# A change to a kernel

A Trainium2 kernel in Tile. Each change is traced through the code before it is run; then its result is given, and at the end why.

## The inputs

From the reference program:

~~~python
D_MODEL = 1024
BATCH = 1
SEQ = 1024
DEPTH = 1
D_ATTN = D_MODEL // 2
HEAD_DIM_A = 64
N_HEADS_A = D_ATTN // HEAD_DIM_A
DILATED_PAIRS = ((128, 1), (512, 4), (2048, 16))
D_REC = D_MODEL - D_ATTN
HGRN_EXPAND = 128
N_HEADS_R = D_REC // HGRN_EXPAND
HEAD_DIM_R = D_REC // N_HEADS_R
HGRN_CHUNK = 32
D_FORGET = N_HEADS_R * HGRN_EXPAND
D_IN = 3 * D_ATTN + 2 * D_FORGET + 2 * D_REC
N_EXPERTS = 32
TOP_K = 4
D_FF = D_MODEL
SWIGLU_LIMIT = 7.0
SWIGLU_ALPHA = 1.702
MOE_BLOCK = 128
EPS = 1e-6
kernel_name = "hymba_style_dilated_attn_hgrn2_moe_block"
_drawn_inputs = setup_inputs
def setup_inputs(seed: int = 0) -> dict:
    key = jax.random.key(seed)
    ks = jax.random.split(key, 20)
    def nrm(k, shape, scale):
        return jax.random.normal(k, shape, jnp.float32) * scale
    return {
        "x": nrm(ks[0], (BATCH, SEQ, D_MODEL), 1.0),
        "c": nrm(ks[1], (BATCH, D_MODEL), 1.0),
        "w_ada": nrm(ks[2], (DEPTH, D_MODEL, 6 * D_MODEL), 0.5 * D_MODEL ** -0.5),
        "b_ada": nrm(ks[3], (DEPTH, 6 * D_MODEL), 0.02),
        "g_pre_mix": 1.0 + nrm(ks[4], (DEPTH, D_MODEL), 0.05),
        "g_post_mix": 1.0 + nrm(ks[5], (DEPTH, D_MODEL), 0.05),
        "w_in": nrm(ks[6], (DEPTH, D_MODEL, D_IN), D_MODEL ** -0.5),
        "attn_norm_w": 1.0 + nrm(ks[7], (DEPTH, D_ATTN), 0.05),
        "hgrn_lb": nrm(ks[8], (DEPTH + 1, D_FORGET), 0.5),
        "hgrn_norm_w": 1.0 + nrm(ks[9], (DEPTH, D_REC), 0.05),
        "w_out": nrm(ks[10], (DEPTH, D_MODEL, D_MODEL), D_MODEL ** -0.5),
        "g_pre_ffn": 1.0 + nrm(ks[11], (DEPTH, D_MODEL), 0.05),
        "g_post_ffn": 1.0 + nrm(ks[12], (DEPTH, D_MODEL), 0.05),
        "w_router": nrm(ks[13], (DEPTH, D_MODEL, N_EXPERTS), D_MODEL ** -0.5),
        "b_router": nrm(ks[14], (DEPTH, N_EXPERTS), 0.01),
        "w_gu": nrm(ks[15], (DEPTH, N_EXPERTS, D_MODEL, 2 * D_FF), D_MODEL ** -0.5),
        "b_gu": nrm(ks[16], (DEPTH, N_EXPERTS, 2 * D_FF), 0.02),
        "w_down": nrm(ks[17], (DEPTH, N_EXPERTS, D_FF, D_MODEL), D_FF ** -0.5),
        "b_down": nrm(ks[18], (DEPTH, N_EXPERTS, D_MODEL), 0.02),
    }
def setup_inputs(seed=0):
    import zlib
    import numpy as np
    out = dict(_drawn_inputs(seed))
    spreads = {}
    factors = {'hgrn_lb': 2.836,
     'hgrn_norm_w': 2.939,
     'g_post_ffn': 4.264,
     'b_router': 2.699,
     'b_gu': 8.0,
     'b_down': 8.0}
    for name, (base, spread) in spreads.items():
        noise = np.random.default_rng([zlib.crc32(name.encode()), seed]).standard_normal(out[name].shape)
        drawn = base * np.exp(spread * noise) if base else spread * noise
        out[name] = __import__('jax').numpy.asarray(drawn.astype(out[name].dtype))
    for name, factor in factors.items():
        out[name] = (out[name] * factor).astype(out[name].dtype)
    return out
~~~

## The kernel

This version passes the check below. Parts that the changes do not touch are left out, as marked.

~~~python
from contextlib import ExitStack
from itertools import chain
import numpy as np
import concourse.bass as bass
import concourse.tile as tile
from concourse import mybir
from concourse.bass import ds
from concourse._compat import with_exitstack
F32 = mybir.dt.float32
F32R = mybir.dt.float32r
BF = mybir.dt.bfloat16
I32 = mybir.dt.int32
# ... lines 13 to 17 left out
DRAM = bass.MemoryType.DRAM
T, D, E, K, FF = 1024, 1024, 32, 4, 1024
NT, KT = T // 128, D // 128
HK = KT // 2
TRASH = 128
# ... lines 23 to 29 stand in the diff
    pass
def consts(g, tc, cst, cm, wk):
    nc = tc.nc
    d = wk.tile([128, 128], F32, name="cdiff", tag="hf")
    nc.gpsimd.iota(d, pattern=[[1, 128]], base=0, channel_multiplier=-1,
                   allow_small_or_imprecise_dtypes=True)
    g.ident = cst.tile([128, 128], F32, name="ident")
# ... lines 37 to 41 left out
    g.fold64 = cst.tile([128, 64], F32, name="fold64")
# ... lines 43 to 47 left out
    g.before = cm.tile([128, 128], BF, name="before")
    nc.vector.tensor_scalar(g.before, d, 0.0, None, op0=OP.is_gt)
    g.ones = cm.tile([128, 128], BF, name="ones")
    nc.vector.memset(g.ones, 1.0)
    g.iota32 = cst.tile([128, 32], F32, name="iota32")
# ... lines 53 to 60 left out
    g.tok = cm.tile([128, NT], I32, name="tok")
    nc.gpsimd.iota(g.tok, pattern=[[128, NT]], base=0, channel_multiplier=1)
    g.ecol = cst.tile([64, 128], F32, name="ecol")
    g.ecol2 = cst.tile([64, 1], F32, name="ecol2")
    nc.gpsimd.iota(g.ecol2, pattern=[[0, 1]], base=0, channel_multiplier=1, allow_small_or_imprecise_dtypes=True)
    g.caps = cst.tile([64, E], F32, name="caps")
# ... lines 67 to 73 left out
    g.st8 = cst.tile([64, 8], F32, name="st8")
# ... lines 75 to 78 left out
def moe_setup(g, tc, cst, wk, dram):
    nc = tc.nc
    g.table = dram.tile([E * TROW, 2], I32, name="table")
    g.hrows = dram.tile([T + TRASH, D], F32, name="hrows")
    g.yacc = dram.tile([T + TRASH, D], F32, name="yacc")
# ... lines 84 to 86 left out
    nc.gpsimd.dma_start(g.yacc[T:T + TRASH, :], z)
    n = E * TROW // 128
    ti = wk.tile([128, n, 2], I32, name="tabinit", tag="pt")
# ... lines 90 to 93 left out
    nc.gpsimd.dma_start(g.table.rearrange("(p n) w -> p n w", p=128), ti)
    g.wr = cst.tile([128, KT, E], F32, name="wr")
    nc.gpsimd.dma_start(g.wr, g.w_router[0].rearrange("(k p) e -> p k e", p=128))
    g.br = cst.tile([128, E], F32, name="br")
    nc.gpsimd.dma_start(g.br, g.b_router.to_broadcast([128, E]))
    g.M = cst.tile([128, NT, E], BF, name="M")
    g.Msum = cst.tile([128, E], F32, name="Msum")
    g.Msb = cst.tile([128, E], BF, name="Msb")
# ... lines 102 to 104 left out
def moe_biases(g, tc, wp, wk):
    nc = tc.nc
    bg = wp.tile([64, 2 * FF], F32, name="bgraw", tag="raw")
    for s in range(2):
        ld = nc.sync.dma_start(bg[32 * s:32 * s + 32], g.b_gu[0])
        tc.add_manual_dep(ld.ins, g.gathered.name, SYNC, reason="the first rows come first")
    g.bg = wk.tile([64, 2 * FF], F32R, name="bgsplit", tag="bgs", bufs=1)
    nc.scalar.activation(g.bg, bg, AF.Copy)
    nc.vector.tensor_sub(g.bg[32:64], bg[32:64], g.bg[32:64].bitcast(F32))
def down_biases(g, tc, wk):
# ... lines 115 to 118 left out
    g.bd = wk.tile([96, D], F32R, name="bd", tag="wada")
    nc.vector.tensor_copy(g.bd, raw)
    nc.vector.tensor_sub(g.bd[64:96], raw[64:96], g.bd[64:96].bitcast(F32))
def router(g, tc, hT, sm, ps):
# ... lines 123 to 129 left out
    nc.scalar.activation(a4, p4[:, :128], AF.Copy)
# ... lines 131 to 133 left out
def router_consts(g, tc, cst, wk, sm, ps):
    nc = tc.nc
    rows = wk.tile([8, 128], F32, name="shfr", tag="oo")
    nc.sync.dma_start(rows, g.mod_d[3:4, :].rearrange("o (k p) -> (o k) p", p=128))
    pt = ps.tile([128, 512], F32, name="psf", tag="tp")
    nc.tensor.transpose(pt[:, :8], rows, g.ident[:8, :8])
    w = wk.tile([128, KT, 128], F32, name="shfw", tag="vt")
    nc.vector.tensor_copy(w, pt[:, :8, None].to_broadcast([128, KT, 128]))
    pl = router(g, tc, w, sm, ps)
    nc.vector.tensor_add(g.br, pl[:, :E], g.br)
def route_tile(g, tc, t, hT, r2, sm, wk, ps):
# ... lines 145 to 147 left out
    nc.vector.scalar_tensor_tensor(lg, pl[:, :E], r2, g.br, op0=OP.mult, op1=OP.add)
# ... lines 149 to 152 left out
    i4 = sm.tile([128, K], F32, name="i4")
    nc.vector.tensor_copy(i4, i8[:, :K])
    nm = sm.tile([128, 1], F32, name="nm")
    nc.vector.tensor_scalar_mul(nm, v8[:, 0:1], -1.0)
    ex = sm.tile([128, K], F32, name="ex")
    sx = sm.tile([128, 1], F32, name="sx")
    nc.scalar.activation(ex, v8[:, :K], AF.Exp, bias=nm, scale=1.0, accum_out=sx)
    oh = sm.tile([128, K, E], F32, name="oh")
    nc.vector.tensor_tensor(oh, g.iota32[:, None, :].to_broadcast([128, K, E]),
                            i4[:, :, None].to_broadcast([128, K, E]), OP.is_equal)
# ... lines 163 to 166 left out
    nc.tensor.matmul(pr[:, :E], g.before, g.M[:, t, :], start=True, stop=False)
    nc.tensor.matmul(pr[:, :E], g.ones, g.Msb, start=False, stop=True)
    nc.vector.tensor_add(g.Msum, g.Msum, m32)
    rs = sm.tile([128, 1], F32, name="rs")
# ... lines 171 to 187 stand in the diff
            in_=tk[:, k, :], in_offset=None)
        for o in g.scats:
            tc.declare_no_dep(st.ins, o, reason="each pair has its own row")
        g.scats.append(st.ins)
    nc.vector.tensor_copy(g.Msb, g.Msum)
# ... lines 193 to 199 stand in the diff
    g3 = sm.tile([128, 3, E], F32R, name="g3")
    nc.vector.tensor_copy(g3[:, 0], G)
    nc.vector.tensor_sub(g3[:, 1], G, g3[:, 0].bitcast(F32))
# ... lines 203 to 216 stand in the diff
    nc.tensor.matmul(pc[:, :E], g.ones, g.Msb, start=True, stop=True)
    key = sm.tile([128, E], F32, name="key")
    nc.vector.scalar_tensor_tensor(key, pc[:, :E], 32.0, g.rev32, op0=OP.mult, op1=OP.add)
    g.ids = cst.tile([128, E], F32, name="ids")
    g.idi = cst.tile([128, E], U32, name="idi")
    g.srt = cst.tile([128, E], F32, name="srt")
    for r in range(4):
        s = slice(8 * r, 8 * r + 8)
        nc.vector.max(g.srt[:, s], key)
        nc.vector.max_index(g.idi[:, s], g.srt[:, s], key)
        if r < 3:
            k2 = sm.tile([128, E], F32, name=f"key{r}")
            nc.vector.match_replace(k2, g.srt[:, s], key, -1.0)
            key = k2
    nc.vector.tensor_copy(g.ids, g.idi)
def split(g, tc, raw, wp):
# ... lines 233 to 235 left out
    nc.scalar.activation(wh, raw, AF.Copy)
# ... lines 237 to 244 left out
def transpose_split(g, tc, src, th, tl, k0, n, ps):
    nc = tc.nc
    pt = ps.tile([128, 512], F32, name="pts", tag="tp")
# ... lines 248 to 250 left out
    nc.scalar.activation(hv, pt[:, :n * 128], AF.Copy)
    nc.vector.tensor_sub(tl[:, k0:k0 + n, :].rearrange("p a b -> p (a b)"), pt[:, :n * 128], hv.bitcast(F32))
def load_gu(g, nc, raw, e, c, s):
    v = g.w_gu[0, ds(e, 1)].rearrange("o (k p) f -> (o p) k f", p=128)[:, s * HK:(s + 1) * HK]
    return [nc.sync.dma_start(raw[:, :, a * 256:(a + 1) * 256], v[:, :, a * FF + c * 256:a * FF + (c + 1) * 256])
            for a in range(2)]
def load_dn(g, nc, raw, e, c, s):
    v = g.w_down[0, ds(e, 1)].rearrange("o (k p) f -> (o p) k f", p=128)[:, s * HK:(s + 1) * HK]
# ... lines 259 to 271 left out
class Expert:
    def __init__(self, g, tc, k, pools):
        self.g, self.tc, self.k, self.n = g, tc, k, CAPS[k]
        self.wp, self.wk, self.sm, self.ps = pools
        self.blocks = [(o, min(128, self.n - o)) for o in range(0, self.n, 128)]
    def piece(self, load, c, s):
        raw = self.wp.tile([128, HK, 512], F32, name="raw", tag="raw")
        loads = load(self.g, self.tc.nc, raw, self.es, c, s)
        if self.g.pieces < 2:
            first = (self.g.scats[-1], self.g.gathered)[self.g.pieces]
            for x in loads:
                self.tc.add_manual_dep(x.ins, first.name, SYNC, reason="the first rows come first")
        self.g.pieces += 1
        return split(self.g, self.tc, raw, self.wp)
    def down_rows(self, c, side, m):
        nc = self.tc.nc
        nb = len(self.blocks)
        if c == 0:
            self.y = [self.wk.tile([128, D], F32, name="y", tag="row") for _ in range(nb)]
        p = []
        for j in range(nb):
            if j % 2 == 0:
                pp = self.ps.tile([128, 2, 512], F32, name="pd", tag="mm")
            p.append(pp[:, j % 2])
        for s in range(2):
            wh, wl = self.piece(load_dn, c, s)
            for j, (o, r) in enumerate(self.blocks):
# ... lines 299 to 303 left out
        for j, (o, r) in enumerate(self.blocks):
            nc.scalar.activation(self.y[j][:r, c * 512:(c + 1) * 512], p[j][:r], AF.Copy,
                                 scale=self.tab[:r, j, 1:2].bitcast(F32))
        if c == 1:
            scatter_rows(self, self.y)
class Few(Expert):
    def prep(self):
# ... lines 311 to 319 left out
        for hf in range(2):
            yield
            transpose_split(g, self.tc, xg[:, hf * 512:(hf + 1) * 512], self.xh, self.xl, 4 * hf, 4, self.ps)
    def gu(self, c, side):
# ... lines 324 to 333 left out
        def finish():
            yield
# ... lines 336 to 339 left out
class Half(Few):
    def prep(self):
# ... lines 342 to 348 left out
        yield
        pt = self.ps.tile([128, 512], F32, name="pxs", tag="tp")
# ... lines 351 to 353 left out
    def parts(self, dst, src):
        nc = self.tc.nc
        nc.scalar.activation(dst[:, :, 0], src, AF.Copy)
# ... lines 357 to 365 left out
    def gu(self, c, side):
# ... lines 367 to 377 left out
        nc.scalar.activation(ev, p, AF.Copy)
        def finish():
            yield
# ... lines 381 to 387 left out
    def down(self, c, side):
# ... lines 389 to 396 left out
        nc.scalar.activation(self.y[0][:, c * 512:(c + 1) * 512], p, AF.Copy, scale=self.tab[:, 0, 1:2].bitcast(F32))
        if c == 1:
            for o in (0, 64):
                scatter(self, self.tab[:64, 0, 0:1], self.y[0][o:o + 64])
class Many(Expert):
    def prep(self):
# ... lines 403 to 413 stand in the diff
                pt = self.ps.tile([128, 512], F32, name="pxb", tag="tp")
                for a in range(4):
                    k0 = (4 * hf + a) * 128
                    nc.tensor.transpose(pt[:, a * r:(a + 1) * r], xg[:r, k0:k0 + 128], g.ident[:r, :r])
                pv = pt[:, :4 * r].rearrange("p (a b) -> p a b", b=r)
                hv = self.x[:, 4 * hf:4 * hf + 4, 0, o:o + r]
                nc.scalar.activation(hv, pv, AF.Copy)
                nc.vector.tensor_sub(self.x[:, 4 * hf:4 * hf + 4, 1, o:o + r], pv, hv.bitcast(F32))
        yield
        pt = self.ps.tile([128, 512], F32, name="pbb", tag="tp")
        nc.tensor.transpose(pt[:, :16], br, g.ident[:16, :16])
        self.bias = self.sm.tile([128, 16], F32, name="bcol", bufs=2)
        nc.vector.tensor_copy(self.bias, pt[:, :16])
    def gemm(self, p, m, wh, wl, s, cols):
        nc, n = self.tc.nc, self.n
        hi, lo = [], []
        for i in range(HK):
            k = s * HK + i
            if self.two:
                hi.append((p[:, :2 * n], wh[:, i, cols], m[:, k].rearrange("p a b -> p (a b)")))
            else:
                hi.append((p[:, :n], wh[:, i, cols], m[:, k, 0]))
                hi.append((p[:, :n], wh[:, i, cols], m[:, k, 1]))
            lo.append((p[:, :n], wl[:, i, cols], m[:, k, 0]))
        seq = hi + lo if s == 0 else lo + hi
        for j, (o, w, x) in enumerate(seq):
            nc.tensor.matmul(o, w, x, start=s == 0 and j == 0, stop=s == 1 and j == len(seq) - 1,
                             skip_group_check=True)
    def gu(self, c, side):
        nc, g, n = self.tc.nc, self.g, self.n
        p = [self.ps.tile([128, 2, 512], F32, name="pgb", tag="mm") for _ in range(2)]
        for s in range(2):
            wh, wl = self.piece(load_gu, c, s)
            for t in range(2):
                for h in range(2):
                    c0 = h * 256 + t * 128
                    self.gemm(p[t][:, h], self.x, wh, wl, s, slice(c0, c0 + 128))
# ... lines 451 to 460 left out
        ft = slice(2 * c, 2 * c + 2)
# ... lines 462 to 466 left out
        nc.scalar.activation(self.a[:, ft, 0], sg, AF.Copy)
        nc.vector.tensor_sub(self.a[:, ft, 1], sg, self.a[:, ft, 0].bitcast(F32))
    def down(self, c, side):
# ... lines 470 to 475 left out
        for s in range(2):
            wh, wl = self.piece(load_dn, c, s)
            for t in range(4):
                self.gemm(p[t // 2][:, t % 2], self.a, wh, wl, s, slice(t * 128, (t + 1) * 128))
            side()
        yt = self.wk.tile([128, 4, n], F32, name="yt", tag="gl")
        for t in range(2):
            ts = slice(2 * t, 2 * t + 2)
            if self.two:
                nc.scalar.activation(yt[:, ts], p[t][:, :, n:2 * n], AF.Copy)
                nc.vector.tensor_add(yt[:, ts], yt[:, ts], p[t][:, :, :n])
            else:
                nc.scalar.activation(yt[:, ts], p[t][:, :, :n], AF.Copy)
        def finish():
            for j, (o, r) in enumerate(self.blocks):
                yield
# ... lines 492 to 494 left out
                nc.scalar.activation(self.y[j][:r, c * 512:(c + 1) * 512], pt[:r, :], AF.Copy,
                                     scale=self.tab[:r, j, 1:2].bitcast(F32))
            if c == 1:
                scatter_rows(self, self.y)
        return finish()
def get_table(b):
    nc, g = b.tc.nc, b.g
# ... lines 502 to 514 stand in the diff
    for j in range((b.n + 127) // 128):
        r = min(128, b.n - 128 * j)
        xg = b.wk.tile([128, D], F32, name="xg", tag="row")
        ga = nc.gpsimd.indirect_dma_start(
            out=xg[:r], out_offset=None, in_=g.hrows[:, :],
            in_offset=bass.IndirectOffsetOnAxis(ap=b.tab[:r, j, 0:1], axis=0))
        out.append(xg)
    g.gathered = ga.ins
    return out
def scatter(b, rows, y):
    b.tc.nc.gpsimd.indirect_dma_start(out=b.g.yacc[:, :], out_offset=bass.IndirectOffsetOnAxis(ap=rows, axis=0),
                                      in_=y, in_offset=None, compute_op=OP.add)
def scatter_rows(b, ys):
    for j, y in enumerate(ys):
        r = min(128, b.n - 128 * j)
        scatter(b, b.tab[:r, j, 0:1], y[:r])
class Side:
    def __init__(self):
        self.todo, self.now = [], 0
    def add(self, steps, wait=1):
        if steps is not None:
            next(steps, None)
            self.todo.append((steps, self.now + wait))
# ... lines 538 to 542 left out
    def step(self):
        if next(self.todo[0][0], self) is self:
            self.todo.pop(0)
    def until(self, steps):
        while any(x is steps for x, _ in self.todo):
            self.step()
def moe(g, tc, wp, wk, sm, ps):
    g.pieces, g.gathered = 0, None
    todo = [(Many if CAPS[k] > 128 else Few if CAPS[k] > 64 else Half)(g, tc, k, (wp, wk, sm, ps)) for k in ORDER]
# ... lines 552 to 559 left out
    for nxt in todo[1:] + [None]:
# ... lines 561 to 565 left out
        last = cur.gu(3, side)
        side.add(last)
# ... lines 568 to 570 left out
        side.until(last)
        side.add(cur.down(0, side))
        last = cur.down(1, side)
        side.add(last)
        if nxt:
            cur = nxt
    side.until(last)
# ... lines 578 to 591 left out
def rstd_sqrt(nc, sm, out, ssq, n, shape, name, bufs=None):
# ... lines 593 to 596 left out
    root = nc.scalar.activation(z, v, AF.Sqrt).ins
# ... lines 598 to 603 left out
def attn_bias(g, tc, cst, wk):
    nc = tc.nc
    g.bias = cst.tile([128, 448], F32, name="bias")
    d = wk.tile([128, 448], F32, name="bd0", tag="pwh")
    di = wk.tile([128, 448], I32, name="bdi", tag="pwh")
# ... lines 609 to 612 left out
    pi = wk.tile([128, 2], I32, name="bpi", tag="oo")
# ... lines 614 to 622 left out
    nc.vector.tensor_copy(di, d)
    acc = wk.tile([128, 448], F32, name="bda", tag="pwl")
    t1 = wk.tile([128, 448], I32, name="bdt", tag="pwl")
    t2 = wk.tile([128, 448], F32, name="bdu", tag="wada")
    nc.vector.tensor_scalar(acc, d, 128.0, None, op0=OP.is_le)
    for dil, win in ((4, 512.0), (16, 2048.0)):
        nc.vector.tensor_scalar(t1, di, dil - 1, None, op0=OP.bitwise_and)
        nc.vector.tensor_copy(t2, t1)
        nc.vector.tensor_scalar(t2, t2, 0.0, None, op0=OP.is_equal)
        if win < 1024:
            nc.vector.scalar_tensor_tensor(t2, d, win, t2, op0=OP.is_le, op1=OP.mult)
        nc.vector.tensor_add(acc, acc, t2)
    nc.vector.scalar_tensor_tensor(acc, d, 0.0, acc, op0=OP.is_ge, op1=OP.mult)
    nc.vector.tensor_scalar(t2, acc, 2.0, 8.0 * float(np.log(2.0)), op0=OP.is_equal, op1=OP.mult)
    nc.vector.tensor_scalar(d, acc, 3.0, 8.0 * float(np.log(3.0)), op0=OP.is_equal, op1=OP.mult)
    nc.vector.tensor_add(t2, t2, d)
    nc.vector.tensor_scalar(d, acc, 0.0, -8.0e30, op0=OP.is_equal, op1=OP.mult)
    nc.vector.tensor_add(g.bias, t2, d)
def ada(g, tc, cst, wk, sm, ps, dram):
# ... lines 642 to 644 left out
    cs = wk.tile([8, 128], F32, name="cs", tag="oo")
    nc.scalar.activation(cs, cr, AF.Sigmoid)
    nc.vector.tensor_mul(cs, cs, cr)
    pt = ps.tile([128, 512], F32, name="pct", tag="tp")
    nc.tensor.transpose(pt[:, :8], cs, g.ident[:8, :8])
    g.cT = cst.tile([128, 8], F32, name="cT")
    nc.vector.tensor_copy(g.cT, pt[:, :8])
    g.onec = cst.tile([128, 1], F32, name="onec")
    nc.vector.memset(g.onec, 1.0)
    g.mod_d = dram.tile([6, D], F32, name="mod_d")
def ada_group(g, tc, q, wk, sm, ps):
    nc = tc.nc
    for s in range(2):
        c0 = q * 2048 + s * 1024
        acc = wk.tile([128, 1024], F32, name="acc", tag="acc")
        for kt in range(KT):
            wt = wk.tile([128, 1024], F32, name="wada", tag="wada")
            ld = nc.sync.dma_start(wt, g.w_ada[0, kt * 128:(kt + 1) * 128, c0:c0 + 1024])
            if q + s + kt == 1:
                tc.add_manual_dep(ld.ins, g.root.name, SYNC, reason="DVE has time from here on")
# ... lines 665 to 669 left out
            yield
# ... lines 671 to 676 left out
        for j in range(2):
            r = slice(32 * j, 32 * j + 1)
# ... lines 679 to 681 left out
def ada_third(g, tc, w, wk, ps):
# ... lines 683 to 693 left out
    nc.scalar.activation(modr[:, :256], pa[:, :256], AF.Copy)
    nc.vector.tensor_copy(modr[:, 256:], pa[:, 256:])
    return modr
def ada_first(g, tc, w, cst, wk, sm, ps):
    nc = tc.nc
    modr = ada_third(g, tc, w, wk, ps)
    pt = ps.tile([128, 512], F32, name="pmt", tag="tp")
# ... lines 701 to 703 left out
    g.shm = cst.tile([128, 8], F32, name="shm")
    g.scm = cst.tile([128, 8], F32, name="scm")
# ... lines 706 to 708 left out
def load_x(g, tc, wk, hf):
    out = []
    for a in range(4):
# ... lines 712 to 714 left out
        out.append(x)
    return out
def turn_x(g, tc, xs, wk, sm, ps, early, evac):
    nc = tc.nc
    sq = sm.tile([128, 4], F32, name="xsq")
    for a, x in enumerate(xs):
        jk = wk.tile([128, D], F32, name="xjk", tag="vt" if a % 2 else "acc")
# ... lines 722 to 727 left out
    if early:
        for a, x in enumerate(xs):
            nc.scalar.activation(x, x, AF.Copy, scale=r[:, a:a + 1])
# ... lines 731 to 734 left out
    yield
    for kt in range(KT):
        pt = ps.tile([128, 512], F32, name="pht", tag=("tp", "s")[kt % 2])
        for a, x in enumerate(xs):
# ... lines 739 to 744 left out
def make_h(g, tc, cst, big, wk, sm, ps, between):
    nc = tc.nc
    x0 = load_x(g, tc, wk, 0)
    w = [big.tile([128, 4, 2048], F32, name=f"wada{i}", tag=t) for i, t in enumerate(("bh", "bl"))]
    for kt in range(KT):
        nc.sync.dma_start(w[kt // 4][:, kt % 4, :], g.w_ada[0, kt * 128:(kt + 1) * 128, 0:2048])
    def keep(kt, pt):
        if kt % 2:
            nc.scalar.activation(g.y[kt][:, :512], pt, AF.Copy)
# ... lines 754 to 758 left out
    g.first = proj_weights(g, tc, 16, wk)
    x1 = load_x(g, tc, wk, 1)
    ada_first(g, tc, w, cst, wk, sm, ps)
    g.hh = big.tile([128, KT, T], F32R, name="hh", tag="bh")
    g.hl = big.tile([128, KT, T], F32R, name="hl", tag="bl")
    def finish(kt, src, hf):
        hs = slice(hf * 512, (hf + 1) * 512)
# ... lines 766 to 770 left out
        if kt % 4 == 3 or (hf == 0 and kt % 4):
            nc.scalar.activation(g.hh[:, kt, hs], full, AF.Copy)
# ... lines 773 to 776 left out
    for kt in range(KT):
        finish(kt, g.y[kt][:, :512], 0)
        if kt == 7:
            next(late)
    for _ in late:
        pass
def vec_cols(g, tc, cst, wk, sm, ps):
    nc = tc.nc
    rows = wk.tile([24, 128], F32, name="vrows", tag="oo")
    nc.sync.dma_start(rows[0:8], g.g_pre_mix.rearrange("o (k p) -> (o k) p", p=128))
    nc.sync.dma_start(rows[8:12], g.attn_norm_w.rearrange("o (k p) -> (o k) p", p=128))
    nc.sync.dma_start(rows[12:16], g.hgrn_norm_w.rearrange("o (k p) -> (o k) p", p=128))
    nc.sync.dma_start(rows[16:24], g.hgrn_lb.rearrange("o (k p) -> (o k) p", p=128))
    pt = ps.tile([128, 512], F32, name="pvt", tag="tp")
    nc.tensor.transpose(pt[:, :24], rows, g.ident[:24, :24])
    v = cst.tile([128, 24], F32, name="vcols")
# ... lines 793 to 802 left out
    g.lb = cst.tile([128, 4], F32, name="lb")
    g.lb1 = cst.tile([128, 4], F32, name="lb1")
    nc.vector.tensor_mul(g.lb, e[:, 0], m)
    nc.vector.tensor_scalar(g.lb1, g.lb, -1.0, 1.0, op0=OP.mult, op1=OP.add)
def proj_weights(g, tc, fb, wk):
# ... lines 808 to 812 left out
    nc.scalar.activation(wh, raw, AF.Copy)
    nc.vector.tensor_sub(wl, raw, wh.bitcast(F32))
    return wh, wl
def proj(g, tc, fb, wk, ps, evac):
    nc = tc.nc
    early, g.first = g.first, None
    wh, wl = early or proj_weights(g, tc, fb, wk)
    for hf in range(2):
        p = ps.tile([128, 512], F32, name="pp", tag="mm")
        hs = slice(hf * 512, (hf + 1) * 512)
# ... lines 823 to 826 left out
        for n, (a, b, kt) in enumerate(order):
            nc.tensor.matmul(p, a[:, kt, :], b[:, kt, hs], start=n == 0, stop=n == 3 * KT - 1)
        evac(p, hf)
def tok_major(g, tc, src, dst, ps, eng):
    nc = tc.nc
    for hf in range(2):
        pt = ps.tile([128, 512], F32, name="ptm", tag="tp")
# ... lines 834 to 837 left out
        if eng == "act":
            nc.scalar.activation(d, pt, AF.Copy)
        else:
            nc.vector.tensor_copy(d, pt)
def hgrn_consts(g, tc, cst, wk):
    nc = tc.nc
    d = wk.tile([128, 128], F32, name="hdist", tag="vt")
    nc.gpsimd.iota(d, pattern=[[1, 128]], base=0, channel_multiplier=-1, allow_small_or_imprecise_dtypes=True)
    nc.vector.tensor_scalar(d, d, 0.0, None, op0=OP.is_ge)
    g.hmask = cst.tile([128, 128], mybir.dt.uint8, name="hmask")
    nc.vector.tensor_copy(g.hmask, d)
    g.at = []
    for i in range(2):
        z = cst.tile([128, 128], F32, name=f"at{i}")
        nc.vector.memset(z, 0.0)
        g.at.append(z)
def hgrn_unit(g, tc, r, wk, sm, ps):
    nc = tc.nc
    f = wk.tile([128, T], F32, name="hf_f", tag="pj")
    def ev_f(p, hf):
        hs = slice(hf * 512, (hf + 1) * 512)
        s = nc.scalar.activation(f[:, hs], p, AF.Sigmoid)
        tc.add_manual_dep(s.ins, g.xroot.name, NOSYNC, reason="table set")
# ... lines 861 to 873 left out
    kk = wk.tile([128, NT, 6, 32], F32, name="h_kk", tag="kk")
    def decay(c, n):
        return pc[:, :, c:c + 1, None].to_broadcast([128, NT, n, 32])
    nc.scalar.activation(kk[:, :, 0], f4[:, :, 0], AF.Copy)
    nc.vector.tensor_mul(kk[:, :, 1:2], f4[:, :, 0:1], decay(1, 1))
    nc.scalar.activation(kk[:, :, 2], f4[:, :, 1], AF.Copy)
    nc.vector.tensor_mul(kk[:, :, 3:5], kk[:, :, 1:3], decay(2, 2))
    nc.scalar.activation(kk[:, :, 5], f4[:, :, 2], AF.Copy)
    nc.vector.tensor_mul(f4[:, :, 0:3], kk[:, :, 3:6], decay(3, 3))
    G = sm.tile([128, NT, 4], F32, name="h_G")
    PB = sm.tile([128, NT], F32, name="h_PB")
# ... lines 885 to 887 left out
    kd = wk.tile([128, NT, 128], F32, name="h_kd", tag="pt")
# ... lines 889 to 891 left out
    def ev_q(p, hf):
        hs = slice(hf * 512, (hf + 1) * 512)
# ... lines 894 to 901 left out
    def ev_v(p, hf):
        nc.scalar.activation(vT[:, hf * 512:(hf + 1) * 512], p, AF.Copy)
    proj(g, tc, 20 + r, wk, ps, ev_v)
    v = wk.tile([128, NT, 128], F32, name="h_v", tag="vt")
    tok_major(g, tc, vT, v, ps, "act")
    y = g.y[4 + r]
    def ev_g(p, hf):
        hs = slice(hf * 512, (hf + 1) * 512)
# ... lines 910 to 912 left out
    o = wk.tile([128, NT, 128], F32, name="h_o", tag="pt")
    sq = sm.tile([128, NT], F32, name="h_sq")
    S = None
    for i in range(NT):
        isl = slice(i * 128, (i + 1) * 128)
        pa = ps.tile([128, 512], F32, name="pat", tag="tp")
        nc.tensor.matmul(pa[:, :128], ke[:, isl], q[:, isl], start=True, stop=True, skip_group_check=True)
        for c in range(1, 4):
            cs = slice(32 * c, 32 * c + 32)
            nc.tensor.matmul(pa[:32 * c, cs], kk[:, i, c * (c - 1) // 2:c * (c + 1) // 2],
                             q[:, i * 128 + 32 * c:i * 128 + 32 * c + 32], start=True, stop=True,
                             skip_group_check=True)
        at = g.at[i % 2]
        nc.vector.copy_predicated(at, g.hmask, pa[:, :128])
        po = ps.tile([128, 512], F32, name="po", tag="o")
        nc.tensor.matmul(po[:, :128], at, v[:, i, :], start=True, stop=i == 0)
        if i:
            nc.tensor.matmul(po[:, :128], qg[:, isl], S, start=False, stop=True)
# ... lines 931 to 937 stand in the diff
                nc.vector.tensor_copy(S1, pd[:, :128])
            S = S1
        nc.scalar.activation(o[:, i, :], po[:, :128], AF.Square, accum_out=sq[:, i:i + 1])
        nc.vector.tensor_copy(o[:, i, :], po[:, :128])
    rs = sm.tile([128, NT], F32, name="h_rs")
    g.root = rstd_sqrt(nc, sm, rs, sq, 128, [128, NT], "h_rv")
    nc.vector.tensor_mul(o, o, rs[:, :, None].to_broadcast([128, NT, 128]))
    for hf in range(2):
        pt = ps.tile([128, 512], F32, name="pyt", tag="tp")
        for a in range(4):
            nc.tensor.transpose(pt[:, a * 128:(a + 1) * 128], o[:, 4 * hf + a, :], g.ident)
        hs = slice(hf * 512, (hf + 1) * 512)
# ... lines 950 to 952 left out
def attn_unit(g, tc, u, wk, sm, ps):
    nc = tc.nc
    tl, last = [], []
    for w in range(3):
        x = wk.tile([128, T], F32, name=f"a_{w}", tag="pj")
        def ev(p, hf, x=x, w=w):
# ... lines 959 to 961 left out
            last.append(nc.scalar.activation(d, p, AF.Copy).ins)
        proj(g, tc, 4 * w + u, wk, ps, ev)
        tl.append(x)
    if u == 0:
        with tc.issue_after(last[0]):
            g.table_set = nc.scalar.preload_act_table_set("natural_log_exp_and_others").ins
        tc.add_manual_dep(g.table_set, g.root.name, NOSYNC, reason="table set")
    q, k, vT = tl
    v = wk.tile([128, NT, 128], F32, name="a_v", tag="vt")
    tok_major(g, tc, vT, v, ps, "act")
    far = wk.tile([128, 2, 4, 128], F32, name="a_far", tag="kk")
    for ch, m in ((0, 128), (1, 64)):
        pt = ps.tile([128, 512], F32, name="pfar", tag="tp")
# ... lines 975 to 977 left out
        nc.scalar.activation(far[:m, ch].rearrange("p r d -> p (r d)"), pt[:m], AF.Copy)
    y = g.y[u]
    for gr in range(4):
# ... lines 981 to 983 left out
        for hh in range(2):
            hs = slice(64 * hh, 64 * hh + 64)
# ... lines 986 to 989 left out
            for qi in range(2):
# ... lines 991 to 999 left out
                if fw:
                    for r in range(4):
                        rr = slice(32 * r, 32 * r + 32)
# ... lines 1003 to 1011 left out
                if u == 0:
                    tc.add_manual_dep(e.ins, g.table_set.name, NOSYNC, reason="table set")
# ... lines 1014 to 1018 left out
                nc.scalar.activation(pt_sb[:, s0:qi + 2, qi, :],
                                     pt[:, :nw].rearrange("p (a b) -> p a b", b=128), AF.Copy)
# ... lines 1021 to 1025 left out
            pts.append(pt_sb)
            next(g.side, None)
# ... lines 1028 to 1030 left out
        for s, qa, qb in near:
            for hh in range(2):
                hs = slice(64 * hh, 64 * hh + 64)
                nc.tensor.matmul(po[hs, qa * 128:qb * 128], v[:, j0 + s, hs], pts[hh][:, s, qa:qb, :],
                                 start=s == 1, stop=gr == 0 and s == 2, skip_group_check=True)
        for ch, m in fars:
            for r in range(4):
                for hh in range(2):
                    hs = slice(64 * hh, 64 * hh + 64)
# ... lines 1040 to 1050 left out
        on = wk.tile([128, 2, 2, 64], F32, name="a_on", tag="oo")
# ... lines 1052 to 1060 left out
        py = ps.tile([128, 512], F32, name="psY", tag="pa")
        for qi in range(2):
            nc.tensor.transpose(py[:, qi * 128:(qi + 1) * 128],
                                on[:, qi].rearrange("p h d -> p (h d)"), g.ident)
        nc.vector.tensor_scalar_mul(y[:, gr * 256:(gr + 1) * 256].rearrange("p (b a r) -> p b a r", b=2, r=4),
                                    by_residue(py[:, :256], 2), g.anw[:, u:u + 1])
# ... lines 1067 to 1080 left out
def wout_split(g, tc, big, wk):
    nc = tc.nc
    g.oh = big.tile([128, KT, D], F32R, name="woh", tag="bh")
    g.ol = big.tile([128, KT, D], F32R, name="wol", tag="bl")
    for kt in range(KT):
        raw = wk.tile([128, D], F32, name="oraw", tag="wraw")
        nc.sync.dma_start(raw, g.w_out[0, kt * 128:(kt + 1) * 128, :])
        nc.scalar.activation(g.oh[:, kt, :], raw, AF.Copy)
        nc.vector.tensor_sub(g.ol[:, kt, :], raw, g.oh[:, kt, :].bitcast(F32))
def mix_out_tile(g, tc, t, wk, sm, ps):
    nc = tc.nc
    tsl = slice(t * 128, (t + 1) * 128)
    ysp = wk.tile([128, 2, KT, 128], F32R, name="ysp", tag="pt", bufs=2)
    for kt in range(KT):
        nc.scalar.activation(ysp[:, 0, kt, :], g.y[kt][:, tsl], AF.Copy)
# ... lines 1096 to 1100 left out
    halves = [slice(hf * 512, (hf + 1) * 512) for hf in range(2)]
    for hf, cs in enumerate(halves):
        p = ps.tile([128, 512], F32, name="pwo", tag=("mm", "s")[t % 2])
        n = 0
        for a, b in ((0, g.oh), (1, g.oh), (0, g.ol)):
            for kt in range(KT):
                nc.tensor.matmul(p, ysp[:, a, kt, :], b[:, kt, cs], start=n == 0, stop=n == 3 * KT - 1)
                n += 1
# ... lines 1109 to 1114 stand in the diff
    rstd(nc, sm, r, s1, D, [128, 1], "o_v")
    sq2 = sm.tile([128, 2], F32, name="o_sq2", bufs=2)
    u = wk.tile([128, D], F32, name="o_u", tag="pj")
    hT = wk.tile([128, KT, 128], F32, name="rhT", tag="pj")
    for hf, cs in enumerate(halves):
        nc.vector.scalar_tensor_tensor(x[:, cs], y[:, cs], r, x[:, cs], op0=OP.mult, op1=OP.add)
        nc.vector.tensor_mul(u[:, cs], x[:, cs], g.scf[:, cs])
        jk = wk.tile([128, 512], F32, name="o_jk", tag="hf")
        nc.scalar.activation(jk, x[:, cs], AF.Square, accum_out=sq2[:, hf:hf + 1])
        pt = ps.tile([128, 512], F32, name="pt", tag="tp")
# ... lines 1125 to 1127 left out
        nc.scalar.activation(hT[:, 4 * hf:4 * hf + 4, :].rearrange("p a b -> p (a b)"), pt, AF.Copy)
    g.x1st.append(nc.sync.dma_start(g.out[0, tsl, :], x).ins)
    s2 = sm.tile([128, 1], F32, name="o_s2", bufs=2)
    nc.vector.tensor_add(s2, sq2[:, 0:1], sq2[:, 1:2])
    r2 = sm.tile([128, 1], F32, name="o_r2", bufs=2)
    rstd(nc, sm, r2, s2, D, [128, 1], "o_v2")
    yield
# ... lines 1135 to 1142 stand in the diff
    g.gf = wk.tile([128, D], F32, name="gf", tag="gl")
    t0 = wk.tile([128, D], F32, name="gf2", tag="gl")
    nc.sync.dma_start(g.gf, g.g_post_ffn.to_broadcast([128, D]))
    nc.sync.dma_start(t0, g.mod_d[5:6, :].to_broadcast([128, D]))
    nc.vector.tensor_mul(g.gf, g.gf, t0)
    one = sm.tile([128, 1], F32, name="f_one")
    nc.scalar.activation(one, g.last_y[:, 0:1], AF.Sqrt, scale=0.0)
def final(g, tc, wp, wk, sm):
    nc = tc.nc
    for t in range(0, NT, 2):
        ys = []
        sq = sm.tile([128, 2], F32, name="f_sq", bufs=2)
        for a in range(2):
            y = wp.tile([128, D], F32, name="fy", tag=("raw", "wh", "raw", "wl")[(t + a) % 4])
            nc.sync.dma_start(y, g.yacc[(t + a) * 128:(t + a + 1) * 128, :])
            jk = wk.tile([128, D], F32, name="fj", tag="row")
            nc.scalar.activation(jk, y, AF.Square, accum_out=sq[:, a:a + 1])
            ys.append(y)
# ... lines 1161 to 1170 left out
        for a, y in enumerate(ys):
            nc.vector.scalar_tensor_tensor(y, y, r[:, a:a + 1], g.gf, op0=OP.mult, op1=OP.mult)
            st = nc.gpsimd.dma_start(g.out[0, (t + a) * 128:(t + a + 1) * 128, :], y, accum_op=OP.add)
            tc.add_manual_dep(st.ins, g.x1st[t + a].name, SYNC, reason="the sum's other part")
def overflow_lists(g, tc, sm, ps):
# ... lines 1176 to 1184 left out
    nb = sm.tile([64, E], F32, name="v_nb")
    nc.vector.tensor_reduce(nb, cm, AX.X, OP.add)
    one = sm.tile([64, E], F32, name="v_one")
    nc.vector.memset(one, 1.0)
    inc = sm.tile([64, E], F32, name="v_inc")
    nc.vector.tensor_tensor_scan(inc, one, nb, 0.0, op0=OP.mult, op1=OP.add)
    g.nov = sm.tile([1, 1], I32, name="nov")
# ... lines 1192 to 1200 left out
    nc.vector.tensor_sub(row, nb, inc)
# ... lines 1202 to 1209 left out
    g.lst = sm.tile([1, 2, 64], I32, name="ovlist")
# ... lines 1211 to 1213 left out
        nc.vector.tensor_copy(g.lst[:, a, :], p[0:1, :64])
def overflow(g, tc, wp, wk, sm, ps):
    nc = tc.nc
    n = nc.values_load(g.nov[0:1, 0:1], min_val=0, max_val=64)
# ... lines 1218 to 1224 stand in the diff
            out=xg, out_offset=None, in_=g.hrows[:, :],
            in_offset=bass.IndirectOffsetOnAxis(ap=tab[:, 0, 0:1], axis=0))
        def turn(src, dst, k0, m):
            pt = ps.tile([128, 512], F32, name="ptv", tag="tp")
            for a in range(m):
# ... lines 1230 to 1232 left out
        for hf in range(2):
            turn(xg[:, hf * 512:(hf + 1) * 512], xt, 4 * hf, 4)
        bias = wp.tile([1, 2 * FF], F32, name="bias1", tag="raw")
        nc.sync.dma_start(bias, g.b_gu[0, ds(es, 1)])
        one = sm.tile([1, 128], F32, name="one1")
        nc.vector.memset(one, 1.0)
        at = wk.tile([128, KT, 128], F32, name="avt", tag="ah")
        y = wk.tile([128, D], F32, name="yv", tag="row")
        for c in range(4):
            p = ps.tile([128, 512], F32, name="pgv", tag="mm")
            nc.tensor.matmul(p, one, bias.rearrange("p (s f) -> p s f", s=2)[:, :, c * 256:(c + 1) * 256],
                             start=True, stop=False)
            for s in range(2):
                raw = wp.tile([128, HK, 512], F32, name="raw", tag="raw")
                load_gu(g, nc, raw, es, c, s)
# ... lines 1248 to 1252 left out
        for c in range(2):
            p = ps.tile([128, 512], F32, name="pdv", tag="mm")
            for s in range(2):
                raw = wp.tile([128, HK, 512], F32, name="raw", tag="raw")
                load_dn(g, nc, raw, es, c, s)
# ... lines 1258 to 1260 left out
            nc.scalar.activation(y[:, c * 512:(c + 1) * 512], p, AF.Copy, scale=tab[:, 0, 1:2].bitcast(F32))
        nc.gpsimd.indirect_dma_start(
            out=g.yacc[:, :], out_offset=bass.IndirectOffsetOnAxis(ap=tab[:, 0, 0:1], axis=0),
# ... lines 1264 to 1266 left out
        self.pool, self.bufs = pool, bufs
    def tile(self, shape, dtype, name=None, tag=None, bufs=None):
        bufs = bufs or self.bufs.get(tag)
        kw = {} if bufs is None else {"bufs": bufs}
        return self.pool.tile(shape, dtype, name=name, tag=tag, **kw)
@with_exitstack
def layer(ctx: ExitStack, tc: tile.TileContext, args):
    g = Ctx()
# ... lines 1275 to 1280 stand in the diff
                  {"mm": 2, "s": 2, "tp": 2, "o": 1, "pa": 1})
        big = mx.enter_context(tc.tile_pool(name="big", bufs=1))
        yp = mx.enter_context(tc.tile_pool(name="yp", bufs=1))
        wk = Pool(mx.enter_context(tc.tile_pool(name="wk", bufs=1)),
                  {"pj": 5, "w": 3, "vt": 1, "pt": 2, "wraw": 2, "wada": 1, "acc": 1, "oo": 2, "kk": 1, "pwh": 2, "pwl": 2, "hf": 1})
        cm = mx.enter_context(tc.tile_pool(name="cm", bufs=1))
        sm = mx.enter_context(tc.tile_pool(name="sm", bufs=1))
        consts(g, tc, cst, cm, wk)
# ... lines 1289 to 1300 left out
        for u in range(NHA):
            attn_unit(g, tc, u, wk, sm, ps)
        for _ in g.side:
            pass
        wout_split(g, tc, big, wk)
# ... lines 1306 to 1320 stand in the diff
              {"row": 6, "xh": 1, "xl": 1, "ah": 1, "al": 1, "xb": 1, "ab": 1, "gl": 2, "sg": 1,
               "gm": 1, "sga": 1, "lc": 1, "act": 1})
    sm = ctx.enter_context(tc.tile_pool(name="sm2", bufs=1))
    moe(g, tc, wp, wk, sm, ps)
    overflow(g, tc, wp, wk, sm, ps)
    final_load(g, tc, wk, sm)
    final(g, tc, wp, wk, sm)
_INS = ["x", "c", "w_ada", "b_ada", "g_pre_mix", "g_post_mix", "w_in", "attn_norm_w", "hgrn_lb", "hgrn_norm_w",
        "w_out", "g_pre_ffn", "g_post_ffn", "w_router", "b_router", "w_gu", "b_gu", "w_down", "b_down"]
# ... lines 1330 to 1344 left out
~~~

## The check

Each version is built for the chip and then run in the instruction-level simulator with its race detector on. The run must end, and the outputs must be finite and agree with the reference within bounds. A version can fail by a data race, a semaphore race, a deadlock, NaN or inf, wrong values, a read of memory that it has not written, or a refusal by the build. The simulator fills memory that was never written with NaN and refuses most reads of bytes that still belong to an earlier tile. Tile gives a tile its slot at its first write; tiles of one tag take their slots in the order in which the code first writes them, while other ready work may be reordered; a deadlock over slots is found when the kernel is built.

## Change 1, to the kernel above

~~~diff
--- before.py
+++ after.py
@@ -23,7 +23,7 @@
 TROW = T + 128
 CAPS = [352, 288, 256, 240, 224, 208, 200, 192, 180, 176, 164, 160, 152, 148, 144, 136] + [128] * 14 + [64] * 2
 ROWS = 192
-ORDER = [k for i, j in enumerate([31, 30, *range(16, 30)]) for k in (i, j)]
+ORDER = [1, 30, 0, 31, 2, 16, 3, 17, 4, 18, 5, 19, 6, 20, 7, 21, 8, 22, 9, 23, 10, 24, 11, 25, 12, 26, 13, 27, 14, 28, 15, 29]
 SYNC = mybir.DependencyInfo(mybir.DependencyClass.Sync, mybir.DependencyReason.DATA)
 NOSYNC = mybir.DependencyInfo(mybir.DependencyClass.NoSync, mybir.DependencyReason.DATA)
 class Ctx:
@@ -171,17 +171,17 @@
     nc.vector.reciprocal(rs, sx)
     gate = sm.tile([128, K], F32, name="gate")
     nc.vector.tensor_scalar_mul(gate, ex, rs)
-    tk = sm.tile([128, K, 2], I32, name="tk", bufs=2)
+    tk = sm.tile([128, K, 2], I32, name="tk", bufs=8)
     nc.vector.tensor_copy(tk[:, :, 0], g.tok[:, t:t + 1].to_broadcast([128, K]))
-    nc.vector.tensor_copy(tk[:, :, 1].bitcast(F32), gate)
+    g.routed = [nc.vector.tensor_copy(tk[:, :, 1].bitcast(F32), gate).ins]
     re = sm.tile([128, E], F32, name="re")
     nc.vector.tensor_add(re, pr[:, :E], g.eoff)
-    tmp = sm.tile([128, K, E], F32, name="tmp")
+    tmp = sm.tile([128, K, E], F32, name="tmp", tag="s512", bufs=3)
     nc.vector.tensor_mul(tmp, oh, re[:, None, :].to_broadcast([128, K, E]))
     df = sm.tile([128, K], F32, name="df")
     nc.vector.tensor_reduce(df, tmp, AX.X, OP.add)
-    di = sm.tile([128, K], I32, name="di", bufs=2)
-    g.routed = nc.vector.tensor_copy(di, df).ins
+    di = sm.tile([128, K], I32, name="di", bufs=8)
+    g.routed.append(nc.vector.tensor_copy(di, df).ins)
     for k in range(K):
         st = nc.gpsimd.indirect_dma_start(
             out=g.table[:, :], out_offset=bass.IndirectOffsetOnAxis(ap=di[:, k:k + 1], axis=0),
@@ -193,7 +193,7 @@
     return oh, gate
 def y_init(g, tc, t, oh, gate, sm, wk, ps):
     nc = tc.nc
-    t2 = sm.tile([128, K, E], F32, name="tmp2")
+    t2 = sm.tile([128, K, E], F32, name="tmp2", tag="s512", bufs=3)
     nc.vector.tensor_mul(t2, oh, gate[:, :, None].to_broadcast([128, K, E]))
     G = sm.tile([128, E], F32, name="G")
     nc.vector.tensor_reduce(G, t2.rearrange("p k e -> p e k"), AX.X, OP.add)
@@ -203,14 +203,15 @@
     nc.vector.tensor_copy(g3[:, 2], G)
     pt = ps.tile([128, 512], F32, name="pgt", tag="pa")
     nc.tensor.transpose(pt[:96, :128], g3.rearrange("p a e -> p (a e)").bitcast(F32), g.ident)
-    gt = sm.tile([96, 128], F32R, name="gt")
+    gt = sm.tile([96, 128], F32R, name="gt", tag="s512", bufs=3)
     nc.vector.tensor_copy(gt, pt[:96, :128])
-    yi = wk.tile([128, D], F32, name="yi", tag="vt")
     for hf in range(2):
+        cs = slice(hf * 512, (hf + 1) * 512)
         py = ps.tile([128, 512], F32, name="py", tag="pa")
-        nc.tensor.matmul(py, gt, g.bd[:, hf * 512:(hf + 1) * 512], start=True, stop=True)
-        nc.scalar.activation(yi[:, hf * 512:(hf + 1) * 512], py, AF.Copy)
-    nc.scalar.dma_start(g.yacc[t * 128:(t + 1) * 128, :], yi)
+        nc.tensor.matmul(py, gt, g.bd[:, cs], start=True, stop=True)
+        yi = g.cst.tile([128, 512], F32, name="yil") if t == NT - 1 else wk.tile([128, 512], F32, name="yi", tag="hf")
+        nc.scalar.activation(yi, py, AF.Copy)
+        nc.scalar.dma_start(g.yacc[t * 128:(t + 1) * 128, cs], yi)
 def sort_experts(g, tc, cst, sm, ps):
     nc = tc.nc
     pc = ps.tile([128, 512], F32, name="pc", tag="o")
@@ -403,11 +404,11 @@
         nc, g, n = self.tc.nc, self.g, self.n
         self.two = 2 * n <= 512
         get_table(self)
-        br = self.sm.tile([16, 128], F32, name="br", bufs=1)
-        nc.gpsimd.dma_start(br, g.b_gu[0, ds(self.eg, 1)].rearrange("o (a f) -> (o a) f", f=128))
         self.x = self.wk.tile([128, KT, 2, n], F32R, name="xb", tag="xb")
         self.a = self.wk.tile([128, KT, 2, n], F32R, name="ab", tag="ab")
         rows = gather_rows(self)
+        br = self.sm.tile([16, 128], F32, name="br", bufs=1)
+        nc.gpsimd.dma_start(br, g.b_gu[0, ds(self.eg, 1)].rearrange("o (a f) -> (o a) f", f=128))
         for hf in range(2):
             for (o, r), xg in zip(self.blocks, rows):
                 yield
@@ -502,13 +503,14 @@
     nb = (b.n + 127) // 128
     b.es = nc.sync.value_load(g.idi[0:1, b.k:b.k + 1], min_val=0, max_val=E - 1)
     b.eg = nc.gpsimd.value_load(g.idi[0:1, b.k:b.k + 1], min_val=0, max_val=E - 1)
-    b.tab = b.sm.tile([128, 3, 2], I32, name="tab", bufs=3)
-    rows = g.table.rearrange("(e b p) w -> e p b w", e=E, p=128)[ds(b.eg, 1), :, :nb, :]
+    b.tab = g.cst.tile([128, 3, 2], I32, name="tab", bufs=3)
+    q, e = (nc.gpsimd, b.eg) if g.gathered else (nc.sync, b.es)
+    rows = g.table.rearrange("(e b p) w -> e p b w", e=E, p=128)[ds(e, 1), :, :nb, :]
     n = min(128, b.n)
     for o in range(0, 128, n):
-        ld = nc.gpsimd.dma_start(b.tab[o:o + n, :nb, :], rows[:, :n].rearrange("o p b w -> (o p) b w"))
-    if g.gathered:
-        b.tc.add_manual_dep(ld.ins, g.gathered.name, NOSYNC, reason="one expert's rows after the other's")
+        ld = q.dma_start(b.tab[o:o + n, :nb, :], rows[:, :n].rearrange("o p b w -> (o p) b w"))
+        if g.gathered:
+            b.tc.add_manual_dep(ld.ins, g.gathered.name, NOSYNC, reason="one expert's rows after the other's")
 def gather_rows(b):
     nc, g = b.tc.nc, b.g
     out = []
@@ -931,7 +933,7 @@
         if i < NT - 1:
             pd = ps.tile([128, 512], F32, name="pdl", tag="s")
             nc.tensor.matmul(pd[:, :128], kd[:, i, :], v[:, i, :], start=True, stop=True)
-            S1 = sm.tile([128, 128], F32, name="h_S", bufs=3)
+            S1 = sm.tile([128, 128], F32, name="h_S", tag="s512", bufs=3)
             if i:
                 nc.vector.scalar_tensor_tensor(S1, S, PB[:, i:i + 1], pd[:, :128], op0=OP.mult, op1=OP.add)
             else:
@@ -1109,6 +1111,7 @@
         jk = wk.tile([128, 512], F32, name="o_jk", tag="hf")
         nc.scalar.activation(jk, p, AF.Square, accum_out=sq[:, hf:hf + 1])
         nc.vector.tensor_mul(y[:, cs], p, g.gm[:, cs])
+    yield
     s1 = sm.tile([128, 1], F32, name="o_s1", bufs=2)
     nc.vector.tensor_add(s1, sq[:, 0:1], sq[:, 1:2])
     r = sm.tile([128, 1], F32, name="o_r", bufs=2)
@@ -1135,8 +1138,10 @@
     route = route_tile(g, tc, t, hT, r2, sm, wk, ps)
     h2 = nc.vector.scalar_tensor_tensor(u, u, r2, g.shf, op0=OP.mult, op1=OP.add)
     if t == NT - 1:
-        tc.add_manual_dep(h2.ins, g.routed.name, NOSYNC, reason="the last routes come first")
+        for r in g.routed:
+            tc.add_manual_dep(h2.ins, r.name, NOSYNC, reason="the last routes come first")
     nc.sync.dma_start(g.hrows[tsl, :], u)
+    yield
     y_init(g, tc, t, *route, sm, wk, ps)
 def final_load(g, tc, wk, sm):
     nc = tc.nc
@@ -1218,7 +1223,7 @@
     with tc.For_i(0, n, 1) as i:
         es = nc.sync.value_load(g.lst[0:1, 0, ds(i, 1)], min_val=0, max_val=E - 1)
         rg = nc.gpsimd.value_load(g.lst[0:1, 1, ds(i, 1)], min_val=0, max_val=E * TROW - 128)
-        tab = sm.tile([128, 3, 2], I32, name="tab", bufs=3)
+        tab = g.cst.tile([128, 3, 2], I32, name="tab", bufs=3)
         nc.gpsimd.dma_start(tab[:, 0, :], g.table[ds(rg, 128), :])
         xg = wk.tile([128, D], F32, name="xg", tag="row")
         nc.gpsimd.indirect_dma_start(
@@ -1275,6 +1280,7 @@
     for n, a in args.items():
         setattr(g, n, a)
     cst = ctx.enter_context(tc.tile_pool(name="cst", bufs=1))
+    g.cst = cst
     dram = ctx.enter_context(tc.tile_pool(name="dram", bufs=1, space=DRAM))
     with ExitStack() as mx:
         ps = Pool(mx.enter_context(tc.tile_pool(name="ps", bufs=1, space=PSUM)),
@@ -1306,15 +1312,12 @@
         bcast_rows(g, tc, wk)
         down_biases(g, tc, wk)
         router_consts(g, tc, cm, wk, sm, ps)
-        before = []
-        for t in range(NT):
-            rows = mix_out_tile(g, tc, t, wk, sm, ps)
-            next(rows)
-            before.append(rows)
-            if t:
-                next(before.pop(0), None)
-        next(before.pop(0), None)
-        sort_experts(g, tc, cst, sm, ps)
+        rows = [mix_out_tile(g, tc, t, wk, sm, ps) for t in range(NT)]
+        for k, t in [('A', 0), ('B', 0), ('A', 1), ('R', 0), ('B', 1), ('A', 2), ('R', 1), ('Y', 0), ('B', 2), ('A', 3), ('R', 2), ('Y', 1), ('B', 3), ('A', 4), ('R', 3), ('Y', 2), ('B', 4), ('A', 5), ('R', 4), ('Y', 3), ('B', 5), ('A', 6), ('R', 5), ('Y', 4), ('B', 6), ('A', 7), ('R', 6), ('Y', 5), ('B', 7), ('R', 7), ('S', 0), ('Y', 6), ('Y', 7)]:
+            if k == "S":
+                sort_experts(g, tc, cst, sm, ps)
+            else:
+                next(rows[t], None)
     ps = Pool(ctx.enter_context(tc.tile_pool(name="ps2", bufs=1, space=PSUM)), {"mm": 3, "tp": 2})
     wp = Pool(ctx.enter_context(tc.tile_pool(name="wp", bufs=1)), {"raw": 4, "wh": 3, "wl": 3})
     wk = Pool(ctx.enter_context(tc.tile_pool(name="wk2", bufs=1)),
~~~

### Trace

1. Hunks in order.
- `ORDER`: a literal list; sets which `CAPS[k]` and class runs at each position.
- `route_tile`: `tk`, `di` go to `bufs=8`; `tmp` joins tag `s512` (3 slots); `g.routed` becomes a list.
- `y_init`: `t2`, `gt` join `s512`; `yi` becomes two `[128, 512]` tiles, tag `hf` (1 slot), or `yil` in `cst` for t = 7; two stores into `g.yacc`.
- `Many.prep`: the `br` load moves behind `gather_rows`.
- `get_table`: `tab` moves to `g.cst`; the first expert loads on `nc.sync` with `b.es`; the NOSYNC edge goes on every load.
- `hgrn_unit`: `S1` joins `s512`.
- `mix_out_tile`: two new `yield`s, giving stages A, B, R, Y.
- `overflow`: `tab` moves to `g.cst`, inside `For_i`.
- `layer`: `g.cst = cst`; a fixed stage list; `sort_experts` moves ahead of Y6 and Y7.

2. `ORDER`: 1, 30, 0, 31, then pairs (2, 16) up to (15, 29). Indices 0 to 31 occur once each. The first expert has n = 288: class `Many`, `two` is false since 576 > 512, nb = 3, blocks 128, 128, 32. `tab[:, :3, :]` fits `[128, 3, 2]`, and `TROW` = 1152 holds 9 blocks. Tag `row` has 6 slots; the neighbours 1/30, 30/0, 0/31 need 3 y plus 1 xg, or 1 y plus 3 xg, plus three y of a finishing expert at most. The driver lines in `moe` are left out, so the overlap cannot be counted exactly.

3. Stage list. A generator has three `yield`s, so four `next` calls run it out. Tile 0: A0, B0, R0, Y0. Tile 4: A4, B4, R4, Y4. Tile 7: A7, B7, R7, Y7. Every tile gets four calls, so each `y_init` runs. R stages run 0 to 7 in order, which keeps `g.Msum`, `g.Msb` and `g.x1st` in tile order. S follows R7, whose `tensor_copy(g.Msb, g.Msum)` writes what `sort_experts` reads.

4. Does `oh` survive from R to Y? `oh = sm.tile([128, K, E], F32, name="oh")` has no `bufs`, and the pool is `tc.tile_pool(name="sm", bufs=1)`. One slot serves all eight `oh` tiles. `gate = sm.tile([128, K], F32, name="gate")` is the same. The hunk raises `tk` and `di` to 8 and leaves these two alone.
- Before the change R and Y were one stage: `oh`(t) was read by `tensor_mul(t2, oh, gate...)` before `oh`(t+1) was traced.
- Now the trace is R0, B1, A2, R1, Y0. `oh`(0) is written in R0 and last read in Y0. `oh`(1) is written in R1, traced before Y0, and needs the only slot.
- The write of `oh`(1) therefore waits for the release of `oh`(0), which needs the `t2`(0) multiply. Both are VectorE instructions. This closes only if the scheduler can place the `t2`(0) multiply ahead of R1's `oh` write. Ready work may be reordered, so the question is whether `t2`(0) can get its slot.

5. Tag `s512`. After the `h_S` tiles, first writes in code order are: `tmp`(0) in R0, `tmp`(1) in R1, `t2`(0) and `gt`(0) in Y0, `tmp`(2) in R2, `t2`(1), `gt`(1), and so on to `tmp`(7), `t2`(6), `gt`(6), `t2`(7), `gt`(7). Each is 512 bytes per partition (4 × 32 × 4; 128 × 4), so the sizes agree and three slots are enough by count.
Tiles of one tag are first written in the order the code writes them. So `t2`(0) is first written after `tmp`(1). Then:
- `tensor_mul(tmp, oh, re...)` of R1 reads `oh`(1);
- `oh`(1) needs the slot of `oh`(0);
- `oh`(0) is released after `tensor_mul(t2, oh, gate...)` of Y0;
- that multiply is the first write of `t2`(0), which stands behind `tmp`(1) in the tag.
This is a cycle: `tmp`(1) → `oh`(1) → release of `oh`(0) → `t2`(0) → `tmp`(1). Free slots in `s512` do not break it, because the order of first writes is what binds. With the former separate tags `tmp` and `tmp2`, `t2`(0) could have been moved ahead; the shared tag removes that way out. The same cycle recurs at R2/Y1 up to R7/Y6.

6. Does any printed line close it? The `Pool` wrapper with per-tag counts is applied to `ps` and `wk`; `sm` is the plain pool with `bufs=1`. The `oh` line is printed without `bufs`, and the diff does not touch it. `y_init(g, tc, t, *route, ...)` takes the very tiles returned by `return oh, gate`, with no copy made in R. `gate`(1) also waits on `t2`(0), which adds a second blocked write without being needed for the cycle. Nothing printed breaks the loop.

7. `S1` in `s512`: S(i) is read while S(i+1) is written, two live of three slots; all are released before R0.

8. Tag `hf`, one slot: order around Y0 is `o_jk` of A2, `yi`(0, 0), `yi`(0, 1), `o_jk` of B2. Each `yi` is written by ScalarE from `py` and freed by its store; `py` on `pa` has one slot and alternates matmul and copy. This serialises, and has no cycle of its own. `yil` has one slot for two tiles: the second copy waits for the first store, which depends only on the first copy. The halves `cs` cover columns 0:512 and 512:1024 of each 128 rows, so `g.yacc` is written in full.

9. PSUM `pa` holds `pgt` and `py`; the tags used by `router` and `pr` are left out. The allocations of `x`, `y` and `sq` in `mix_out_tile` are left out too; `pj` (5 slots) holds `u` and `hT` from B(t) to R(t), and B(t+1) follows R(t) in the list.

10. `get_table` on `nc.sync`: `g.gathered` is None for the first expert, so `e = b.es`, loaded by `nc.sync.value_load`, matches the issuing engine; I32 to I32 needs no cast. It reads `g.table`, a DRAM pool tile written by the scatters; `declare_no_dep` is declared among scatters only, so the load keeps its edges to them. For `Half`, both loads now carry the edge. `br` is written before its transpose, which comes later in `prep`.

11. `tab` in `cst` from `overflow` shares the tag with the experts' tiles as it did in `sm2`: 3 × 24 bytes before padding. Growth in `cst` is 2 KiB for `yil`, against three 512-byte tags merged away in `sm`; the total cannot be formed from the printed lines.

12. Weighing. The slot cycle of step 5 follows from printed lines, holds on every schedule, and is met at build time before any simulation. An SBUF shortage from `yil` is possible and unproven, and ranks below. The remaining risk to this forecast is a scheduler that frees `t2`(0) from the tag order. The build is expected to report a deadlock between `oh` and `s512` at R1/Y0.

Verdict before the run: it deadlocks (chance of passing: 12 in 100).

### Result

The version deadlocked.

~~~text
DeadlockException: Deadlock detected!
Tile oh_5531 (needed by I-5532, InstTensorTensor from kernel.py::161) is waiting for a slot of tag 'oh' (without tag= or offset=, a tile's tag is its name) of pool 'sm' (bufs=1); all of that tag's slots are held by oh_5339.
Tile gate_5542 (needed by I-5543, InstTensorScalarPtr from kernel.py::173) is waiting for a slot of tag 'gate' (without tag= or offset=, a tile's tag is its name) of pool 'sm' (bufs=1); all of that tag's slots are held by gate_5350.
Tile pwo_6091 (needed by I-6092, InstMatmult from kernel.py::1109) is waiting for a slot of tag 's' of pool 'ps' (bufs=2); all of that tag's slots are held by pwo_5663, pwo_5691.
Tile pwo_6305 (needed by I-6306, InstMatmult from kernel.py::1109) is waiting for a slot of tag 'mm' of pool 'ps' (bufs=2); all of that tag's slots are held by pwo_5877, pwo_5905.
Tile ysp_6498 (needed by I-6499, InstActivation from kernel.py::1097) is waiting for a slot of tag 'pt' of pool 'wk' (bufs=2); all of that tag's slots are held by ysp_6070, ysp_6284.
If the tiles on a line above must be live at the same time, raise bufs= for their tag or give some of them another tag.
  line 1344, in kernel: with tile.TileContext(nc) as tc:
~~~

## Trying a fix

Steps 4 and 5 found it: oh_5531 at line 161 and gate_5542 at line 173 are R1's, and their holders oh_5339 and gate_5350 are R0's, kept for Y0. Two tiles' routes are live at once, so each of the two tags needs a second slot.

~~~diff
--- before.py
+++ after.py
@@ -158,5 +158,5 @@
     sx = sm.tile([128, 1], F32, name="sx")
     nc.scalar.activation(ex, v8[:, :K], AF.Exp, bias=nm, scale=1.0, accum_out=sx)
-    oh = sm.tile([128, K, E], F32, name="oh")
+    oh = sm.tile([128, K, E], F32, name="oh", bufs=2)
     nc.vector.tensor_tensor(oh, g.iota32[:, None, :].to_broadcast([128, K, E]),
                             i4[:, :, None].to_broadcast([128, K, E]), OP.is_equal)
@@ -170,5 +170,5 @@
     rs = sm.tile([128, 1], F32, name="rs")
     nc.vector.reciprocal(rs, sx)
-    gate = sm.tile([128, K], F32, name="gate")
+    gate = sm.tile([128, K], F32, name="gate", bufs=2)
     nc.vector.tensor_scalar_mul(gate, ex, rs)
     tk = sm.tile([128, K, 2], I32, name="tk", bufs=8)
~~~

With two slots R1 can write its own oh and gate, so tmp of R1 completes and t2 of Y0 may follow it in s512. R2 then needs the slots of tile 0, released in Y0, which stands before R2; the same holds up to R7 after Y5. The new cost is 512 bytes per partition for oh and a little for gate. An SBUF shortage together with yil, or a fault hidden by the deadlock, remains possible but less likely. Chance of passing: 80 in 100.

The patched version passed the check.

The run confirms that second slots for `oh` and `gate`, together, end the deadlock; the patched version was not run on a chip. The patch cures the fault and keeps the stage order and the merged `s512`, at the price of SBUF space. "each of the two tags needs a second slot" claims too much: step 6 leaves `gate` out of the cycle, and its hunk was not tested alone. Separate tags for `tmp` and `tmp2` are another place to mend.

## Why change 1 failed

The rule that decides is Tile's: tiles of one tag are first written in code order, so under `tag="s512"` `t2`(t) cannot be moved ahead of `tmp`(t+1). Before the change R and Y were one stage: the `t2`(t) multiply was traced before `oh`(t+1), and one slot of `oh` was enough. The cycle is found at build.

On a chip. The build stops while the instructions are being ordered, so no program exists and nothing reaches a chip.

The trace in hindsight. Step 5 decided it, on the one-slot facts of step 4. Step 3 errs in crediting the R stages with the order of `g.x1st`: `g.x1st.append` stands before the second `yield`, in stage B, and the B stages also run 0 to 7, so the order holds. Step 11's count of merged tags is right: `tmp`, `tmp2` and `gt` join the 3 slots of `h_S`, six slots become three, and 1536 bytes are saved. The deadlock agrees with the main forecast of step 12 that the tag order binds. The shortage of SBUF that step 12 held possible did not come: the patched version fits with `yil` and the second slot of `oh`. Separate tags are the way out that step 5 names. Steps 2 and 9 rested on left-out lines (the `moe` driver, the `router` and `pr` tags, `x`, `y`, `sq`).

To carry over. When a change defers a tile's last reader past the next trip's writer in a one-slot tag, check whether that reader can still be moved ahead. It cannot if its output shares a tag with an earlier-traced tile that depends on the blocked write, so tag merges and stage reordering must be checked together.
